# A change to a kernel

A Trainium2 kernel in Tile for eight cores. Each change is traced through the code before it is run; then its result is given, and at the end why.

## The inputs

From the reference program:

~~~python
D_MODEL = 1024
BATCH = 1
SEQ = 256
DEPTH = 2
CHUNK = 64
HEAD_DIM = 64
A_HEADS = 8
A_WIDTH = A_HEADS * HEAD_DIM
A_LEFT_CHUNKS = 8
A_BAND = (A_LEFT_CHUNKS + 1) * CHUNK
REL_CLIP = 256
POOL_WINDOWS = (2, 4, 8, 16)
POOL_GROUPS = 4
POOL_GROUP_DIM = 128
B_WIDTH = POOL_GROUPS * POOL_GROUP_DIM
C_HEADS = 4
C_QK_WIDTH = C_HEADS * 2 * HEAD_DIM
C_V_DIM = 2 * HEAD_DIM
C_WIDTH = C_HEADS * C_V_DIM
Q_BLOCK = 128
ROPE_THETA = 500000.0
ROPE_DIM = HEAD_DIM // 4
N_BRANCH = 3
IN_SIZES = [A_WIDTH] * 3 + [B_WIDTH] + [C_QK_WIDTH] * 2 + [C_WIDTH] + [D_MODEL] * N_BRANCH
D_IN = sum(IN_SIZES)
N_EXPERTS = 64
TOP_K = 8
N_GROUPS = 8
TOPK_GROUPS = 4
EXPERT_DIM = 256
ROUTED_SCALE = 2.5
DISPATCH_BLOCK = 128
DN_ALPHA = (2 * DEPTH) ** 0.25
DN_BETA = (8 * DEPTH) ** -0.25
LN_EPS = 1e-5
RMS_EPS = 1e-5
kernel_name = "hybrid_chunk_causal_moe_trunk"
_drawn_inputs = setup_float32
def setup_float32(seed: int = 0) -> dict:
    key = jax.random.key(0)
    ks = jax.random.split(key, 24)
    L, D, E, F = DEPTH, D_MODEL, N_EXPERTS, EXPERT_DIM
    def nrm(k, shape, scale):
        return jax.random.normal(k, shape, jnp.float32) * scale
    return {
        "x": nrm(ks[0], (BATCH, SEQ, D), 1.0),
        "w_in": nrm(ks[1], (L, D, D_IN), D ** -0.5),
        "rel_bias": nrm(ks[2], (L, A_HEADS, 2 * REL_CLIP + 1), 0.2),
        "pool_w": nrm(ks[3], (L, POOL_GROUPS, POOL_GROUP_DIM, POOL_GROUP_DIM), POOL_GROUP_DIM ** -0.5),
        "pool_scale": 1.0 + nrm(ks[4], (L, B_WIDTH), 0.05),
        "lambda_q1": nrm(ks[5], (L, HEAD_DIM), 0.1),
        "lambda_k1": nrm(ks[6], (L, HEAD_DIM), 0.1),
        "lambda_q2": nrm(ks[7], (L, HEAD_DIM), 0.1),
        "lambda_k2": nrm(ks[8], (L, HEAD_DIM), 0.1),
        "subln_g": 1.0 + nrm(ks[9], (L, C_V_DIM), 0.05),
        "w_branch_a": nrm(ks[10], (L, A_WIDTH, D), A_WIDTH ** -0.5),
        "w_branch_b": nrm(ks[11], (L, B_WIDTH, D), B_WIDTH ** -0.5),
        "w_branch_c": nrm(ks[12], (L, C_WIDTH, D), C_WIDTH ** -0.5),
        "w_out": nrm(ks[13], (L, D, D), D ** -0.5 * DN_BETA),
        "ln1_g": 1.0 + nrm(ks[14], (L, D), 0.05),
        "ln1_b": nrm(ks[15], (L, D), 0.02),
        "router_w": nrm(ks[16], (L, D, E), D ** -0.5),
        "router_bias": nrm(ks[17], (L, E), 0.01),
        "expert_w_gate_up": nrm(ks[18], (L, E, D, 2 * F), D ** -0.5),
        "expert_w_down": nrm(ks[19], (L, E, F, D), F ** -0.5 * DN_BETA),
        "shared_w_gate_up": nrm(ks[20], (L, D, 2 * F), D ** -0.5),
        "shared_w_down": nrm(ks[21], (L, F, D), F ** -0.5 * DN_BETA),
        "ln2_g": 1.0 + nrm(ks[22], (L, D), 0.05),
        "ln2_b": nrm(ks[23], (L, D), 0.02),
    }
def setup_float32(seed=0):
    import zlib
    import numpy as np
    out = dict(_drawn_inputs(seed))
    spreads = {}
    factors = {}
    for name, (base, spread) in spreads.items():
        noise = np.random.default_rng([zlib.crc32(name.encode()), seed]).standard_normal(out[name].shape)
        drawn = base * np.exp(spread * noise) if base else spread * noise
        out[name] = __import__('jax').numpy.asarray(drawn.astype(out[name].dtype))
    for name, factor in factors.items():
        out[name] = (out[name] * factor).astype(out[name].dtype)
    return out
def setup_inputs():
    return {k: jnp.asarray(v).astype(jnp.bfloat16) for k, v in setup_float32(0).items()}
~~~

## The kernel

This version passes the check below. Parts that the changes do not touch are left out, as marked.

~~~python
import numpy as np
import concourse.bass as bass
from concourse import mybir
BF = mybir.dt.bfloat16
F16 = mybir.dt.float16
F32 = mybir.dt.float32
ALU = mybir.AluOpType
ACT = mybir.ActivationFunctionType
AX = mybir.AxisListType
ALL = ("core_a", "core_b", "hbm")
GROUPS = [list(range(8))]
CAP = 4.9
ALPHA = 4 ** 0.25
NEG = -60000.0
def input_shard_spec():
    return {
        "rel_bias": (None, ALL, None),
        "pool_w": (None, ("core_a", "core_b"), None, "hbm"),
        "pool_scale": (None, ALL),
        "w_branch_a": (None, None, ALL),
        "w_branch_b": (None, None, ALL),
        "w_branch_c": (None, None, ALL),
        "expert_w_gate_up": (None, ALL, None, None),
        "expert_w_down": (None, ALL, None, None),
        "shared_w_down": (None, ALL, None),
    }
def _tables():
    p = np.arange(128)
    ident = np.eye(128)
    perm = np.zeros((128, 128))
    cos = np.ones((128, 256))
    sin = np.zeros((128, 256))
    inv = 500000.0 ** (-np.arange(0, 16, 2) / 16.0)
    ang = np.arange(256)[None, :] * inv[:, None]
    for c in (0, 64):
        for d in range(8):
            perm[c + d + 8, c + d] = -1.0
            perm[c + d, c + d + 8] = 1.0
            cos[c + d] = cos[c + d + 8] = np.cos(ang[d])
            sin[c + d] = sin[c + d + 8] = np.sin(ang[d])
# ... lines 41 to 53 left out
    iota = np.ones((128, 1)) * (np.arange(64) + 1)[None, :]
    common = np.concatenate([ident, perm, cos, sin, mrow, q2, blk, sel4, tri, np.ones((128, 128)), iota], 1)
    t = np.arange(256)
    per = []
# ... lines 58 to 68 left out
def kernel(tc, ins, outs):
    import contextlib
    with contextlib.ExitStack() as st:
        st.enter_context(tc.manual_schedule())
        _Kernel(tc, ins, outs, st).run()
class _Kernel:
    def __init__(self, tc, ins, outs, st):
        self.tc, self.ins, self.outs, self.nc = tc, ins, outs, tc.nc
        self.pool = st.enter_context(tc.sbuf_pool(name="sb", bufs=1))
        self.wp = st.enter_context(tc.sbuf_pool(name="wp", bufs=1))
        self.ep = st.enter_context(tc.sbuf_pool(name="ep", bufs=8))
        self.wk = st.enter_context(tc.sbuf_pool(name="wk", bufs=1))
        self.psum = st.enter_context(tc.psum_pool(name="ps", bufs=8))
        self.hist = []
        self.gate = None
        self.turn = 0
    def bank(self, name, dt=F32):
        return self.psum.tile([128, 512 if dt == F32 else 1024], dt, tag="b", name=name)
    def after(self, inst, prev, why):
        self.tc.add_manual_dep(inst, prev.name, mybir.DependencyInfo(mybir.DependencyClass.Sync, mybir.DependencyReason.DATA), reason=why)
    def load(self, out, in_, cap=CAP):
        d = self.nc.sync.dma_start(out=out, in_=in_).ins
        if self.gate is not None:
            self.after(d, self.gate, "exchange first")
            self.gate = None
        rows = 1
        for n in out.shape[:-1]:
# ... lines 96 to 105 left out
    def load_wz(self, l, depth, between=None):
        wz = self.wp.tile([128, 8, 1088], BF, name="wz", tag="wz")
        src = self.ins["w_in"][l].rearrange("(k p) c -> p k c", p=128)
        pid, hd = self.pid, self.hd
        def part(cols):
            for base, mul, w, o in cols:
                self.load(wz[:, :, o:o + w], src[:, :, bass.ds(mul + base, w)], depth)
        part(((2560, hd * 128, 128, 256), (2048, hd * 128, 128, 128),
              (0, pid * 64, 64, 0), (512, pid * 64, 64, 64)))
        if between is not None:
            between()
        part(((3072, hd * 128, 128, 448), (1024, pid * 64, 64, 384), (1536, hd * 128, 128, 576)))
        return wz, lambda a=0, b=3: part(((3584, pid * 128, 128, 704), (4608, pid * 128, 128, 832), (5632, pid * 128, 128, 960))[a:b])
    def load_bias(self, l, G, depth):
        rb = self.ins["rel_bias"][l, 0]
        for i in range(2):
            self.load(G[:, i, :], bass.AP(tensor=rb.tensor, offset=rb.offset + 1 + 128 * i, ap=[[1, 128], [1, 256]]), depth)
    def load_mixer_a(self, l, depth, G=None):
        wp, ins, load = self.wp, self.ins, self.load
        d = {}
        if G is None:
            G = wp.tile([128, 2, 256], BF, name="G", tag="G")
            self.load_bias(l, G, depth)
        d["G"] = G
        pw = d["pw"] = wp.tile([128, 64], BF, name="pw", tag="pw")
        load(pw[:], ins["pool_w"][l, 0], depth)
        psc = d["psc"] = wp.tile([128, 1], BF, name="psc", tag="psc")
        load(psc[64:128, :], ins["pool_scale"][l].rearrange("(d o) -> d o", o=1), depth)
        sg = d["sg"] = wp.tile([128, 1], BF, name="sg", tag="sg")
        load(sg[:], ins["subln_g"][l].rearrange("(d o) -> d o", o=1), depth)
        return d
    def load_mixer_b(self, l, d, depth):
        wp, ins, load = self.wp, self.ins, self.load
        wab = d["wab"] = wp.tile([128, 8, 128], BF, name="wab", tag="wab")
        wc = d["wc"] = wp.tile([128, 4, 128], BF, name="wc", tag="wc")
        load(wab[0:64], ins["w_branch_a"][l].rearrange("(r p) c -> p r c", p=64), depth)
        load(wab[64:128], ins["w_branch_b"][l].rearrange("(r p) c -> p r c", p=64), depth)
        def rest():
            load(wc[:], ins["w_branch_c"][l].rearrange("(r p) c -> p r c", p=128), depth)
# ... lines 145 to 147 left out
        if l == 0:
            wo = d["wo"] = self.wk.tile([128, 1024], BF, name="wo0", tag="fd")
            load(wo[:], ins["w_out"][l, bass.ds(self.pid * 128, 128), :], depth)
    def load_wo(self, l, d, depth):
        wo = d["wo"] = self.wp.tile([128, 8, 1024], BF, name="wo", tag="wo")
        s = self.ins["w_out"][l].rearrange("(r p) c -> p r c", p=128)
        for r in range(0, 8, 2):
            self.load(wo[:, r:r + 2, :], s[:, r:r + 2, :], depth)
    def load_router(self, l, d, depth):
        wp, ins, load = self.wp, self.ins, self.load
        rw = d["rw"] = wp.tile([128, 8, 64], BF, name="rw", tag="rw")
        load(rw[:], ins["router_w"][l].rearrange("(k p) c -> p k c", p=128), depth)
        rbb = d["rbb"] = wp.tile([32, 64], BF, name="rbb", tag="rbb")
        load(rbb[:], ins["router_bias"][l].partition_broadcast(32), depth)
    def load_shared(self, l, d, depth):
        wp, ins, load = self.wp, self.ins, self.load
        wsg = d["wsg"] = wp.tile([128, 8, 64], BF, name="wsg", tag="wsg")
        ssrc = ins["shared_w_gate_up"][l].rearrange("(k p) c -> p k c", p=128)
        for u in range(2):
            load(wsg[:, :, 32 * u:32 * u + 32], ssrc[:, :, bass.ds(self.pid * 32 + 256 * u, 32)], depth)
        wsd = d["wsd"] = wp.tile([32, 1024], BF, name="wsd", tag="wsd")
        load(wsd[:], ins["shared_w_down"][l], depth)
    def expert_parts(self, l, experts):
        def parts():
            for p in range(4):
                for e in (2 * p, 2 * p + 1):
                    s = self.ins["expert_w_gate_up"][l, e].rearrange("(k p) c -> p k c", p=128)
                    gu = experts[e][0] = self.ep.tile([128, 8, 512], BF, name="gu", tag="gu")
                    for h in range(2):
                        self.load(gu[:, 4 * h:4 * h + 4, :], s[:, 4 * h:4 * h + 4, :])
                        yield
                for e in (2 * p, 2 * p + 1):
                    experts[e][1] = self.ep.tile([128, 2, 1024], BF, name="dn", tag="dn")
                    self.load(experts[e][1][:], self.ins["expert_w_down"][l, e].rearrange("(k p) c -> p k c", p=128))
                    yield
        it, done = parts(), [0]
        def upto(n):
            while done[0] < min(n, 24):
                next(it)
                done[0] += 1
        return upto
    def layer_norm(self, t32, l, which, outs):
        nc, wk, V, mm = self.nc, self.wk, self.nc.vector, self.nc.tensor.matmul
        mv = self.mv
        jk = wk.tile([128, 256], F16, name="jk2", tag="at")
        nc.scalar.activation(jk[:], t32[:], ACT.Square, accum_out=mv[:, 1:2])
        pm = self.bank("pm")
        V.tensor_scalar_mul(mv[:, 2:3], mv[:, 0:1], -1.0)
        mm(pm[:, 0:3], lhsT=self.blk32[:], rhs=self.epsv[:], start=True, stop=False)
        self.warm(2)
        mm(pm[:, 0:3], lhsT=self.blk32[:], rhs=mv[:], start=False, stop=True)
        self.warm(3)
        var = wk.tile([128, 1], F32, name="var", tag="var")
        V.tensor_scalar(out=var[:], in0=pm[:, 0:1], scalar1=pm[:, 2:3], scalar2=pm[:, 1:2], op0=ALU.mult, op1=ALU.add)
        rstd = wk.tile([128, 1], F32, name="rstd", tag="rstd")
        nc.gpsimd.tensor_tensor(out=rstd[:], in0=var[:], in1=self.mhalf[:], op=ALU.pow)
        u = wk.tile([128, 256], F32, name="u", tag="u")
        V.scalar_tensor_tensor(out=u[:], in0=t32[:], scalar=pm[:, 0:1], in1=self.lnb[:, l, 2 * which, :], op0=ALU.subtract, op1=ALU.mult)
        for o in outs:
            V.scalar_tensor_tensor(out=o[:], in0=u[:], scalar=rstd[:], in1=self.lnb[:, l, 2 * which + 1, :], op0=ALU.mult, op1=ALU.add)
    def warm(self, n):
        b = self.bank("warm")
        for _ in range(n):
            g = self.nc.tensor.matmul(b[:], lhsT=self.zero[:, 0:128], rhs=self.zero[:], start=True, stop=True)
        return g.ins
    def collective(self, outs, sems=1):
        self.turn = 1 - self.turn
        return self.tc.collective(replica_groups=GROUPS, shared_outs=outs, sems=sems, stream=self.turn)
    def run(self):
        nc, tc, ins, pool, wk, bank = self.nc, self.tc, self.ins, self.pool, self.wk, self.bank
        V, S, mm = nc.vector, nc.scalar, nc.tensor.matmul
# ... lines 219 to 227 left out
        self.zero = pool.tile([128, 512], F16, name="zero")
        V.memset(self.zero[:], 0.0)
        self.warm(6)
        xf = ins["x"][0]
        xin = [wk.tile([128, 1024], BF, name=f"xin{i}", tag="ysl", bufs=2) for i in range(2)]
        identb = pool.tile([128, 128], BF, name="identb")
        tab = pool.tile([128, common.shape[1]], F16, name="tab")
        ptab = pool.tile([128, per.shape[2]], F16, name="ptab")
        xres0 = pool.tile([128, 256], BF, name="xres0")
        lamin = pool.tile([128, 4, 2, 64], BF, name="lamin")
        lnp = wk.tile([4, 2, 4, 256], BF, name="lnp", tag="ysb")
        S.dma_start(out=identb[:], in_=identb_d[:, :])
        nc.sync.dma_start(out=xin[0][:], in_=xf[0:128, :])
        S.dma_start(out=xin[1][:], in_=xf[128:256, :])
        S.dma_start(out=tab[:, 0:n1], in_=common_d[:, 0:n1])
        S.dma_start(out=ptab[:], in_=per_d[bass.ds(pid, 1)].rearrange("o p c -> (o p) c"))
        G0 = self.wp.tile([128, 2, 256], BF, name="G", tag="G")
# ... lines 245 to 256 left out
        experts = [[None, None] for _ in range(8)]
        more_experts = self.expert_parts(0, experts)
        o = 0
        cut = {}
        for nm, w in (("ident", 128), ("perm", 128), ("cos", 256), ("sin", 256), ("mrow", 192), ("q2", 128), ("blk", 128), ("sel4", 128), ("tri", 128), ("ones", 128), ("iota", 64)):
            cut[nm] = tab[:, o:o + w]
            o += w
        ident = cut["ident"]
        cosq, sinq, maskc, mg = ptab[:, 0:128], ptab[:, 128:256], ptab[:, 256:512], ptab[:, 512:1024]
        mv = self.mv = pool.tile([128, 3], F32, name="mv")
        mhalf = self.mhalf = pool.tile([128, 1], F32, name="mhalf")
        V.memset(mhalf[:], -0.5)
        epsv = self.epsv = pool.tile([128, 3], F32, name="epsv")
        V.memset(epsv[:], 0.0)
        V.memset(epsv[:, 1:2], 256e-5)
        xTc = wk.tile([128, 8, 256], BF, name="xT0", tag="xc")
        for i in range(2):
# ... lines 274 to 276 left out
            for a in range(2):
                (V.tensor_copy if a else S.copy)(
                    xTc[:, 4 * a:4 * a + 4, 128 * i:128 * i + 128],
                    pt[:, 512 * a:512 * a + 512].rearrange("p (c t) -> p c t", c=4))
            self.warm(2)
        lnb = self.lnb = pool.tile([128, 2, 4, 256], BF, name="lnb")
        lamv = pool.tile([128, 2], F32, name="lamv")
        blk32 = self.blk32 = pool.tile([128, 128], F32, name="blk32")
        sel4b = pool.tile([4, 128], BF, name="sel4b")
        LAM0 = [0.8 - 0.6 * float(np.exp(-0.3 * l)) for l in range(2)]
        def setup_lambda():
            lp = wk.tile([128, 2, 2, 64], F32, name="lp", tag="th", bufs=2)
            V.tensor_mul(lp[:], lamin[:, 0:4:2], lamin[:, 1:4:2])
            ls = pool.tile([128, 2, 2], F32, name="ls")
            V.tensor_reduce(out=ls[:], in_=lp[:], axis=AX.X, op=ALU.add)
            le = pool.tile([128, 2, 2], F32, name="le")
            S.activation(le[:], ls[:], ACT.Exp)
            V.tensor_sub(lamv[:], le[:, 0, :], le[:, 1, :])
            for l in range(2):
                V.tensor_scalar_add(lamv[:, l:l + 1], lamv[:, l:l + 1], LAM0[l])
        def setup_params():
            V.tensor_copy(blk32[:], cut["blk"])
            V.tensor_copy(sel4b[:], cut["sel4"][0:4, :])
            for l in range(2):
                for a in range(2):
                    pb = bank("pb")
                    mm(pb[:], lhsT=sel4b[:], rhs=lnp[:, l, 2 * a:2 * a + 2, :], start=True, stop=True)
                    S.copy(lnb[:, l, 2 * a:2 * a + 2, :].rearrange("p a f -> p (a f)"), pb[:])
        slot_q = lambda c: (c % 2) * 4 + c // 2
        xres = xres0
        xT = None
        for l in range(2):
            if l == 0:
                moving = lambda c: xTc[:, c, :]
                mine_q = lambda c: xTc[:, c, bass.ds(half * 128, 128)]
                r3 = lambda ap: ap
            else:
# ... lines 314 to 316 left out
                xTc = wk.tile([128, 8, 256], F16, name="xTc", tag="xc")
                for a in range(2):
                    (V.tensor_copy if a else nc.gpsimd.tensor_copy)(xTc[:].rearrange("p (j a) (r t) -> p a r j t", a=2, r=8)[:, a], xT[:, :, 4 * a:4 * a + 4, :])
            Y = wk.tile([128, 8, 384], F16, name="Y", tag="rx", bufs=2)
            with self.collective([Y[:]]) as cc:
                mt = wk.tile([128, 4096], F16, name="mt", tag="mt")
# ... lines 323 to 326 left out
                msg = wk.tile([128, 384], F16, name="msg", tag="msg")
                bkc, bq, bqk = bank("bkc"), bank("bq"), bank("bqk")
                for k in range(8):
                    g = mm(r3(bkc[:, 0:256]), lhsT=wz[:, k, 256:384], rhs=moving(k), start=k == 0, stop=k == 7)
                if l:
                    more_experts(3)
                for k in range(8):
                    mm(r3(bq[:, 0:128]), lhsT=wz[:, k, 128:256], rhs=mine_q(k), start=k == 0, stop=k == 7)
                kc = wk.tile([128, 256], F16, name="kc", tag="kc")
                S.copy(kc[:], bkc[:, 0:256])
                qc = wk.tile([128, 128], F16, name="qc", tag="qc")
                S.mul(qc[:], bq[:, 0:128], 0.125)
                if not l:
                    self.warm(4)
                for k in range(8):
                    mm(r3(bqk[:, 0:256]), lhsT=wz[:, k, 0:128], rhs=moving(k), start=k == 0, stop=k == 7)
                mm(bkc[:, 256:512], lhsT=cut["perm"], rhs=kc[:], start=True, stop=True)
                mm(bq[:, 128:256], lhsT=cut["perm"], rhs=qc[:], start=True, stop=True)
                kr = wk.tile([128, 256], F16, name="kr", tag="kr")
                k1 = wk.tile([128, 256], F16, name="k1", tag="k1")
                qr = wk.tile([128, 128], F16, name="qr", tag="qr")
                q1 = wk.tile([128, 128], F16, name="q1", tag="q1")
                V.tensor_mul(kr[:], kc[:], cut["cos"])
                V.tensor_mul(qr[:], qc[:], cosq)
                qa = wk.tile([64, 256], F16, name="qa", tag="qa")
                S.mul(qa[:], bqk[0:64, 0:256], 0.125)
                ka = wk.tile([64, 256], F16, name="ka", tag="ka")
                S.copy(ka[:], bqk[64:128, 0:256])
                V.tensor_mul(k1[:], bkc[:, 256:512], cut["sin"])
                V.tensor_add(kr[:], kr[:], k1[:])
                V.tensor_mul(q1[:], bq[:, 128:256], sinq)
                V.tensor_add(qr[:], qr[:], q1[:])
                def project_values():
                    for i in range(2):
                        bv = bank("bv")
                        for k in range(8):
                            mm(bv[:, 0:320], lhsT=xTc[:, k, 128 * i:128 * i + 128], rhs=wz[:, k, 384:704], start=k == 0, stop=k == 7)
                        S.copy(vt[:, i, :], bv[:, 0:320])
                def score():
                    G = mix["G"]
                    sC = [bank(f"sC{c}") for c in range(2)]
                    for c in range(2):
                        dst = sC[c][:, 0:256]
                        mm(dst, lhsT=qr[64 * c:64 * c + 64, :], rhs=kr[64 * c:64 * c + 64, :], start=True, stop=False)
                        mm(dst, lhsT=ident, rhs=maskc, start=False, stop=True)
                    sA = bank("sA")
                    for i in range(2):
                        n = 128 * (i + 1)
                        dst = sA[:, 256 * i:256 * i + n]
                        mm(dst, lhsT=qa[:, 128 * i:128 * i + 128], rhs=ka[:, 0:n], start=True, stop=False)
                        lo = 256 - n
                        mm(dst, lhsT=ident, rhs=G[:, i, lo:256][:, ::-1], start=False, stop=False)
                        mm(sA[:, 256 * i + n - 64:256 * i + n], lhsT=cut["mrow"][0:1, 0:128], rhs=cut["mrow"][0:1, 128:192], start=False, stop=True)
                    return sA, sC
                nmx = wk.tile([128, 4], F32, name="nmx", tag="nmx")
                sm = wk.tile([128, 4], F32, name="sm", tag="sm")
                rs = wk.tile([128, 4], F32, name="rs", tag="rs")
                def softmax(sA, sC):
                    for c in range(2):
                        V.tensor_reduce(out=nmx[:, 2 + c:3 + c], in_=sC[c][:, 0:256], axis=AX.X, op=ALU.max, negate=True)
                        S.activation(pC[:, c, :], sC[c][:, 0:256], ACT.Exp, bias=nmx[:, 2 + c:3 + c], accum_out=sm[:, 2 + c:3 + c])
                    for i in range(2):
                        n = 128 * (i + 1)
                        V.tensor_reduce(out=nmx[:, i:i + 1], in_=sA[:, 256 * i:256 * i + n], axis=AX.X, op=ALU.max, negate=True)
                        S.activation(pA[:, 128 * i:128 * i + n], sA[:, 256 * i:256 * i + n], ACT.Exp, bias=nmx[:, i:i + 1], accum_out=sm[:, i:i + 1])
                if l:
                    project_values()
                    sA, sC = score()
                    pmx = bank("pmx")
                    for i in range(2):
                        mm(pmx[:, 0:256], lhsT=vt[:, i, 192:320], rhs=mg[:, 256 * i:256 * i + 256], start=i == 0, stop=i == 1)
                    softmax(sA, sC)
                else:
                    self.warm(4)
                    sA, sC = score()
                    self.warm(3)
                    softmax(sA, sC)
                    setup_lambda()
                    project_values()
                    pmx = bank("pmx")
                    for i in range(2):
# ... lines 408 to 410 left out
                at = wk.tile([128, 256], F16, name="at", tag="at")
                V.scalar_tensor_tensor(out=at[:], in0=pC[:, 0, :], scalar=rs[:, 2:3], in1=pC[:, 1, :], op0=ALU.mult, op1=ALU.subtract)
                V.reciprocal(rs[:, 0:2], sm[:, 0:2])
                for i in range(2):
                    V.tensor_scalar_mul(pAn[:, 128 * i:128 * i + 128 * (i + 1)], pA[:, 128 * i:128 * i + 128 * (i + 1)], rs[:, i:i + 1])
                mx = wk.tile([128, 256], F16, name="mx", tag="mx")
                S.copy(mx[:], pmx[:, 0:256])
                last_gate = [None]
                def gates(b):
                    bg = bank("bg")
                    for k in range(8):
                        last_gate[0] = mm(r3(bg[:, 0:256]), lhsT=wz[:, k, 704 + 128 * b:832 + 128 * b], rhs=moving(k), start=k == 0, stop=k == 7)
                    return lambda: S.activation(gt[:, b, :], bg[:, 0:256], ACT.Tanh, scale=0.5)
                late = [gates(b) for b in range(2)] if l else []
                ptC = bank("ptC", F16)
                for n, blkin in enumerate((at[:, 0:128], at[:, 128:256])):
                    nc.tensor.transpose(ptC[:, n * 128:n * 128 + 128], blkin, ident)
                S.copy(pT[:, 384:640], ptC[:, 0:256])
                ptA = bank("ptA", F16)
                for n, blkin in enumerate((pAn[:, 0:128], pAn[:, 128:256], pAn[:, 256:384])):
                    nc.tensor.transpose(ptA[:, n * 128:n * 128 + 128], blkin, ident)
                V.tensor_copy(pT[:, 0:384], ptA[:, 0:384])
                oC = bank("oC")
                mm(oC[:, 0:128], lhsT=pT[:, 384:512], rhs=vt[:, 0, 64:192], start=True, stop=False)
                mm(oC[:, 0:128], lhsT=pT[:, 512:640], rhs=vt[:, 1, 64:192], start=False, stop=True)
                oA = bank("oA")
                mm(oA[0:64, 0:256], lhsT=vt[:, 0, 0:64], rhs=pT[:, 0:256], start=True, stop=False)
                mm(oA[0:64, 128:256], lhsT=vt[:, 1, 0:64], rhs=pT[:, 256:384], start=False, stop=True)
                pyb = bank("pyb")
                mm(pyb[64:128, 0:256], lhsT=mix["pw"][:], rhs=mx[:], start=True, stop=True)
                jk = wk.tile([128, 128], F16, name="jk", tag="jk")
                ms = wk.tile([128, 1], F32, name="ms", tag="ms")
# ... lines 443 to 445 left out
                sg32 = wk.tile([128, 1], F32, name="sg32", tag="sg32")
                V.tensor_scalar_mul(sg32[:], mix["sg"][:], 1.0 - LAM0[l])
                psc32 = wk.tile([128, 1], F32, name="psc32", tag="psc32")
                V.tensor_copy(psc32[64:128, :], mix["psc"][64:128, :])
                V.tensor_scalar_mul(msg[64:128, 0:256], pyb[64:128, 0:256], psc32[64:128, :])
                on = wk.tile([128, 128], F16, name="on", tag="on")
                V.tensor_scalar_mul(on[:], oC[:, 0:128], ms[:])
                S.copy(msg[0:64, 0:256], oA[0:64, 0:256])
                self.warm(3)
                poT = bank("poT", F16)
                nc.tensor.transpose(poT[:, 0:128], on[:], ident)
                V.tensor_scalar_mul(msg[:, 256:384], poT[:, 0:128], sg32[:])
                inc = cc.remote_dma_broadcast_einops(Y[:], msg[:], remote_sem=cc.sems[0], repeat="R p f -> S p R f")
                for b in range(2 if l else 0, 3):
                    late.append(gates(b))
                    if b == (2 if l else 0):
                        self.gate = last_gate[0].ins
                        if l == 0:
                            self.load_router(0, mix, CAP)
                            self.load_shared(0, mix, CAP)
                        more_experts(5 if l else 4)
                for f in late:
                    f()
                if l == 0:
                    setup_params()
                xa = wk.tile([128, 256], F32, name="xa", tag="xa")
                V.tensor_scalar_mul(xa[:], xres[:], ALPHA)
                self.warm(4)
                cc.wait_inc(cc.sems[0], inc, acquire=[Y[:]])
            part_out = l == 0
            if part_out:
                hr = wk.tile([128, 8, 256], F16, name="hr", tag="rx", bufs=2)
            else:
                hr = wk.tile([128, 8, 32], F16, name="M", tag="M", bufs=1)
            with self.collective([hr[:]]) as cc:
                bA, bB, bC = bank("bA"), bank("bB"), bank("bC")
                for r in range(8):
                    mm(bA[:, 0:256], lhsT=mix["wab"][0:64, r, :], rhs=Y[0:64, r, 0:256], start=r == 0, stop=r == 7)
                    mm(bB[:, 0:256], lhsT=mix["wab"][64:128, r, :], rhs=Y[64:128, r, 0:256], start=r == 0, stop=r == 7)
                for h in range(4):
                    mm(bC[:, 0:256].rearrange("p (a t) -> p a t", a=2), lhsT=mix["wc"][:, h, :], rhs=Y[:, 2 * h:2 * h + 2, 256:384], start=h == 0, stop=h == 3)
                for b, bk in enumerate((bA, bB, bC)):
                    V.scalar_tensor_tensor(out=ma[:, b, :], in0=gt[:, b, :], scalar=1.0, in1=bk[:, 0:256], op0=ALU.add, op1=ALU.mult)
                    if b == 1:
                        V.tensor_add(ma[:, 0, :], ma[:, 0, :], ma[:, 1, :])
                g = self.warm(4 if part_out else 7)
                mg_ = wk.tile([128, 256], F16, name="mgd", tag="mgd")
                gm_ = V.tensor_add(mg_[:], ma[:, 0, :], ma[:, 2, :])
                if part_out:
                    hsb = wk.tile([128, 2, 1024], F16, name="hsb", tag="ysb")
                    tot = 0
                    for i in range(2):
                        for n in range(2):
                            bo = bank("bo")
                            mm(bo[:], lhsT=mg_[:, i::2], rhs=mix["wo"][:, 512 * n:512 * n + 512], start=True, stop=True)
                            (S.copy if n else V.tensor_copy)(hsb[:, i, 512 * n:512 * n + 512], bo[:])
                        tot += cc.remote_dma_broadcast_einops(hr[64 * i:64 * i + 64], hsb[:, i, :], remote_sem=cc.sems[0],
                                                              rearrange="R (S t) (j f) -> S (j t) R f", sizes=dict(t=16, j=4))
                    g = self.warm(5)
                else:
                    tot = cc.remote_dma_broadcast_einops(hr[:], mg_[:], remote_sem=cc.sems[0], rearrange="R p (S t) -> S p R t")
                    g = gm_.ins
                self.gate = g
                more_experts(8)
                cc.wait_inc(cc.sems[0], tot, acquire=[hr[:]])
            x1t = wk.tile([128, 2, 1024], F16, name="x1t", tag="rx", bufs=2)
            wtok = wk.tile([128, 2, 8], F16, name="wtok", tag="wtok")
            with self.collective([x1t[:], wtok[:]], sems=2) as cc:
                bh = bank("bh")
                for r in range(8):
                    if part_out:
                        mm(bh[:, 0:256], lhsT=cut["q2"], rhs=hr[:, r, :], start=r == 0, stop=r == 7)
                    else:
                        for j in range(4):
                            mm(bh[32 * j:32 * j + 32, 0:256], lhsT=hr[:, r, :], rhs=mix["wo"][:, r, 256 * j:256 * j + 256], start=r == 0, stop=r == 7, tile_position=(0, 32 * j))
                t1 = wk.tile([128, 256], F32, name="t1", tag="t")
                V.scalar_tensor_tensor(out=t1[:], in0=bh[:, 0:256], scalar=0.5, in1=xa[:], op0=ALU.mult, op1=ALU.add, accum_out=mv[:, 0:1])
                x1 = wk.tile([128, 256], F32, name="x1", tag="x1")
                x1h = wk.tile([128, 256], F16, name="x1h", tag="x16")
                self.layer_norm(t1, l, 0, [x1h, x1])
                tot = 0
                for i in range(2):
                    tot += cc.remote_dma_broadcast_einops(x1t[:, i, :], x1h[i::2, :], remote_sem=cc.sems[0], repeat="R (j t) f -> S (R t) (j f)", sizes=dict(j=4))
                rbh = wk.tile([32, 64], F32, name="rbh", tag="rbh")
                nc.gpsimd.tensor_scalar_add(rbh[:], mix["rbb"][:], 0.5)
                x1l = wk.tile([128, 256], F16, name="x1l", tag="x1l")
                gx = V.tensor_sub(x1l[:], x1[:], x1h[:])
                ptx = bank("ptx", F16)
                x32 = wk.tile([128, 2, 256], F16, name="x32", tag="x32")
                for n, part in enumerate((x1h, x1l)):
                    for a in range(2):
                        nc.tensor.transpose(ptx[:, 256 * n + a * 128:256 * n + (a + 1) * 128], part[:, a * 128:(a + 1) * 128], ident)
                    g = (V.tensor_copy if n else S.copy)(x32[:, n, :], ptx[:, 256 * n:256 * n + 256])
                self.gate = gx.ins
                more_experts(10)
                blg = bank("blg")
                for n in range(2):
                    for c in range(8):
                        s = slot_q(c)
                        mm(blg[0:32, 0:64], lhsT=x32[:, n, 32 * s:32 * s + 32], rhs=mix["rw"][:, c, :], start=n + c == 0, stop=n + c == 8)
                rth = wk.tile([32, 64], F32, name="rth", tag="rth")
                S.activation(rth[:], blg[0:32, 0:64], ACT.Tanh, scale=0.5)
                ch = wk.tile([32, 64], F32, name="ch", tag="ch")
                V.scalar_tensor_tensor(out=ch[:], in0=rth[:], scalar=0.5, in1=rbh[:], op0=ALU.mult, op1=ALU.add)
                sc = wk.tile([32, 64], F32, name="sc", tag="sc")
                nc.gpsimd.tensor_scalar(out=sc[:], in0=rth[:], scalar1=0.5, scalar2=0.5, op0=ALU.mult, op1=ALU.add)
                g8 = wk.tile([32, 8, 8], F32, name="g8", tag="g8")
                for g in range(8):
                    V.max(out=g8[:, g, :], in_=ch[:, 8 * g:8 * g + 8])
                gs = wk.tile([32, 8], F32, name="gs", tag="gs")
                V.tensor_add(gs[:], g8[:, :, 0], g8[:, :, 1])
                gm = wk.tile([32, 8], F32, name="gm", tag="gm")
                V.max(out=gm[:], in_=gs[:])
                pen = wk.tile([32, 8], F32, name="pen", tag="pen")
                V.tensor_scalar(out=pen[:], in0=gs[:], scalar1=gm[:, 3:4], scalar2=1.0, op0=ALU.is_ge, op1=ALU.subtract)
                mk = wk.tile([32, 64], F32, name="mk", tag="mk")
                V.scalar_tensor_tensor(out=mk[:].rearrange("p (g e) -> p g e", g=8), in0=pen[:].unsqueeze(2).to_broadcast([32, 8, 8]), scalar=1e30,
                                       in1=ch[:].rearrange("p (g e) -> p g e", g=8), op0=ALU.mult, op1=ALU.add)
                t8 = wk.tile([32, 8], F32, name="t8", tag="t8")
                g = V.max(out=t8[:], in_=mk[:])
                ws = wk.tile([32, 64], F32, name="ws", tag="ws")
                wsum = wk.tile([32, 1], F32, name="wsum", tag="wsum")
                V.scalar_tensor_tensor(out=ws[:], in0=mk[:], scalar=t8[:, 7:8], in1=sc[:], op0=ALU.is_ge, op1=ALU.mult, accum_out=wsum[:])
                V.reciprocal(wsum[:], wsum[:])
                self.gate = g.ins
                more_experts(99)
                w16 = wk.tile([32, 64], F16, name="w16", tag="w16")
                V.tensor_scalar(out=w16[:], in0=ws[:], scalar1=wsum[:], scalar2=1.25, op0=ALU.mult, op1=ALU.mult)
                self.warm(1)
                totw = 0
                for i in range(2):
# ... lines 577 to 579 left out
            yr = wk.tile([128, 8, 256], F16, name="yr", tag="rx", bufs=2)
            with self.collective([yr[:]]) as cc:
                xTs = wk.tile([128, 8, 2, 128], F16, name="xTs", tag="xc")
                for h in range(2):
                    pt = bank("pt", F16)
                    for c in range(4):
                        for i in range(2):
                            nc.tensor.transpose(pt[:, (2 * c + i) * 128:(2 * c + i + 1) * 128], x1t[:, i, (4 * h + c) * 128:(4 * h + c + 1) * 128], ident)
                    S.copy(xTs[:, 4 * h:4 * h + 4].rearrange("p c i t -> p (c i t)"), pt[:])
                self.warm(3)
                mov1 = lambda c: xTs[:, c].rearrange("p i t -> p (i t)")
                bs = bank("bs")
                for c in range(8):
                    mm(bs[0:64, 0:256], lhsT=mix["wsg"][:, c, :], rhs=mov1(c), start=c == 0, stop=c == 7)
                ths = wk.tile([32, 256], F32, name="ths", tag="u")
                S.activation(ths[:], bs[0:32, 0:256], ACT.Tanh, scale=0.5)
                us = wk.tile([32, 256], F32, name="us", tag="xa")
                S.mul(us[:], bs[32:64, 0:256], 0.5)
                hs = wk.tile([32, 2, 128], F16, name="hs", tag="hs")
                self.warm(4)
                msk = wk.tile([128, 2, 8], F16, name="msk", tag="msk")
                g = V.tensor_single_scalar(out=msk[:], in_=wtok[:], scalar=0.0, op=ALU.is_gt)
                w32 = wk.tile([128, 2, 8], F32, name="w32", tag="w32")
                nc.gpsimd.tensor_copy(w32[:], wtok[:])
                bp = bank("bp")
                mm(bp[:, 0:8], lhsT=cut["tri"], rhs=msk[:, 0, :], start=True, stop=True)
                mm(bp[:, 8:16], lhsT=cut["tri"], rhs=msk[:, 1, :], start=True, stop=False)
                mm(bp[:, 8:16], lhsT=cut["ones"], rhs=msk[:, 0, :], start=False, stop=True)
                mm(bp[:, 16:24], lhsT=cut["ones"], rhs=msk[:, 0, :], start=True, stop=False)
                mm(bp[:, 16:24], lhsT=cut["ones"], rhs=msk[:, 1, :], start=False, stop=True)
                yb = [bank(f"yb{n}") for n in range(4)]
                posm = wk.tile([128, 2, 8], F32, name="posm", tag="posm")
                V.scalar_tensor_tensor(out=posm[:], in0=bp[:, 0:16].rearrange("p (i e) -> p i e", i=2), scalar=1.0, in1=msk[:], op0=ALU.add, op1=ALU.mult)
                sels, selws, xgs, ups, ysls = {}, {}, {}, {}, {}
                mo = wk.tile([128, 4096], F16, name="mo", tag="mt")
                def sel_stage(p):
                    sel = mo[:, 2048 + 256 * p:2304 + 256 * p].rearrange("p (i s) -> p i s", i=2)
                    for i in range(2):
                        for q in range(2):
                            e = 2 * p + q
                            V.tensor_scalar(out=sel[:, i, 64 * q:64 * q + 64], in0=cut["iota"], scalar1=posm[:, i, e:e + 1], scalar2=None, op0=ALU.is_equal)
                    sels[p] = sel
                def selw_stage(p):
                    sel = mo[:, 3072 + 256 * p:3328 + 256 * p].rearrange("p (i s) -> p i s", i=2)
                    for i in range(2):
                        for q in range(2):
                            e = 2 * p + q
                            nc.gpsimd.tensor_scalar(out=sel[:, i, 64 * q:64 * q + 64], in0=sels[p][:, i, 64 * q:64 * q + 64], scalar1=w32[:, i, e:e + 1], scalar2=None, op0=ALU.mult)
                    selws[p] = sel
                def gather_stage(p):
                    xg = mo[:, 1024 * (p % 2):1024 * (p % 2) + 1024].rearrange("p (c s) -> p c s", c=8)
                    for h in range(2):
                        bx = bank("bx")
                        for c in range(4):
                            for i in range(2):
                                mm(bx[:, 128 * c:128 * c + 128], lhsT=x1t[:, i, (4 * h + c) * 128:(4 * h + c + 1) * 128], rhs=sels[p][:, i, :], start=i == 0, stop=i == 1)
                        (V.tensor_copy if h else S.copy)(xg[:, 4 * h:4 * h + 4, :].rearrange("p c s -> p (c s)"), bx[:])
                    xgs[p] = xg
                def up_stage(p):
# ... lines 639 to 645 left out
                    th = wk.tile([128, 256], F32, name="th", tag="th", bufs=2)
                    S.activation(th[:], bh_[:, 0:256], ACT.Tanh, scale=0.5)
                    V.scalar_tensor_tensor(out=th[:], in0=th[:], scalar=1.0, in1=bh_[:, 0:256], op0=ALU.add, op1=ALU.mult)
                    ht = wk.tile([128, 2, 2, 64], F16, name="ht", tag="ht", bufs=2)
                    V.tensor_mul(ht[:].rearrange("p q f s -> p (q f s)"), th[:], bh_[:, 256:512])
                    ups[p] = ht
                def down_stage(p):
                    ht = ups[p]
                    ysl = wk.tile([128, 1024], F16, name="ysl", tag="ysl", bufs=2)
                    ysls[p] = ysl
                    bys = []
                    def drain(n):
                        if p == 3:
                            V.tensor_copy(ysl[:, 512 * n:512 * n + 256], bys[n][:, 0:256])
                            S.copy(ysl[:, 512 * n + 256:512 * n + 512], bys[n][:, 256:512])
                        else:
                            (S.copy if n else V.tensor_copy)(ysl[:, 512 * n:512 * n + 512], bys[n][:])
                    for n in range(2):
                        by = bank("by")
# ... lines 665 to 671 left out
                def scatter_stage(p):
                    for i in range(2):
                        for n in range(2):
                            mm(yb[2 * i + n][:], lhsT=swt[:, p, i, :], rhs=ysls[p][:, 512 * n:512 * n + 512], start=False, stop=p == 3)
# ... lines 676 to 682 left out
                mxc = wk.tile([128, 1], F32, name="mxc", tag="mxc")
                V.tensor_reduce(out=mxc[:], in_=bp[:, 16:24], axis=AX.X, op=ALU.max)
                mxi = wk.tile([128, 1], mybir.dt.int32, name="mxi", tag="mxi")
# ... lines 686 to 689 left out
                swt = wk.tile([128, 4, 2, 128], F16, name="swt", tag="swt")
# ... lines 691 to 697 left out
                for i in range(2):
                    for n in range(2):
                        mm(yb[2 * i + n][:], lhsT=hs[:, i, :], rhs=mix["wsd"][:, 512 * n:512 * n + 512], start=True, stop=False)
                bsw = bank("bsw", F16)
                for k in range(4):
                    for i in range(2):
                        nc.tensor.transpose(bsw[:, (2 * k + i) * 128:(2 * k + i + 1) * 128], selws[k][:, i, :], ident)
                S.copy(swt[:].rearrange("p a i t -> p (a i t)"), bsw[:])
                gather_stage(3)
                up_stage(2)
# ... lines 708 to 714 left out
                with tc.If(nmax > 64):
                    wov = wk.tile([128, 2, 8], F16, name="wov", tag="wov")
                    V.scalar_tensor_tensor(out=wov[:], in0=posm[:], scalar=64.5, in1=w32[:], op0=ALU.is_ge, op1=ALU.mult)
                    with tc.For_i(0, 8) as e:
                        we = wk.tile([128, 2, 1], F16, name="we", tag="we")
                        V.tensor_copy(we[:], wov[:, :, bass.ds(e, 1)])
                        bw = bank("bw")
                        for i in range(2):
                            mm(bw[:, 128 * i:128 * i + 128], lhsT=we[:, i, :].to_broadcast([128, 128]), rhs=ident, start=True, stop=True)
                        wb = wk.tile([128, 256], F16, name="wb", tag="wb")
                        S.copy(wb[:], bw[:, 0:256])
                        for f in range(2):
                            fg = wk.tile([128, 2, 8, 128], BF, name="fg", tag="ysb")
                            fd = wk.tile([128, 1024], BF, name="fd", tag="fd")
# ... lines 729 to 735 left out
                            fth = wk.tile([128, 256], F32, name="fth", tag="th", bufs=2)
# ... lines 737 to 739 left out
                            fh = wk.tile([128, 256], F16, name="fh", tag="ht", bufs=2)
# ... lines 741 to 746 left out
                ysb = wk.tile([128, 2, 1024], F16, name="ysb", tag="ysb", bufs=1)
                tot = 0
                for i in range(2):
                    for n in range(2):
                        (S.copy if n else V.tensor_copy)(ysb[:, i, 512 * n:512 * n + 512], yb[2 * i + n][:])
                    tot += cc.remote_dma_broadcast_einops(yr[64 * i:64 * i + 64], ysb[:, i, :], remote_sem=cc.sems[0],
                                                          rearrange="R (S t) (j f) -> S (j t) R f", sizes=dict(t=16, j=4))
                V.tensor_scalar_mul(x1[:], x1[:], ALPHA)
                g = self.warm(5)
                self.warm(6 if l else 7)
                if l == 0:
                    self.gate = g
                    more()
                    rest = self.load_mixer_b(1, mix_n, CAP)
# ... lines 761 to 763 left out
            if last:
                rx = wk.tile([128, 2, 1024], BF, name="xlast", tag="rx", bufs=2)
            else:
                rx = wk.tile([128, 8, 256], F16, name="xT", tag="rx", bufs=2)
            with self.collective([rx[:]], sems=1 + last) as cc:
                bt = bank("bt")
                for r in range(8):
                    g = mm(bt[:, 0:256], lhsT=cut["q2"], rhs=yr[:, r, :], start=r == 0, stop=r == 7)
                t2 = wk.tile([128, 256], F32, name="t2", tag="t")
                V.scalar_tensor_tensor(out=t2[:], in0=bt[:, 0:256], scalar=1.0, in1=x1[:], op0=ALU.mult, op1=ALU.add, accum_out=mv[:, 0:1])
                if not last:
                    x2 = wk.tile([128, 256], F32, name="x2", tag="x2")
                    x2h = wk.tile([128, 256], F16, name="x2h", tag="x16")
                    self.layer_norm(t2, l, 1, [x2h, x2])
                    pt = bank("ptx", F16)
                    for a in range(2):
                        nc.tensor.transpose(pt[:, a * 128:(a + 1) * 128], x2h[:, a * 128:(a + 1) * 128], ident)
                    xm = wk.tile([128, 256], F16, name="xm", tag="x32")
                    g = S.copy(xm[:], pt[:, 0:256])
                    self.warm(6)
                    inc = cc.remote_dma_broadcast_einops(rx[:], xm[:], remote_sem=cc.sems[0], repeat="R p f -> S p R f")
                    cc.wait_inc(cc.sems[0], inc, acquire=[rx[:]])
                    more_experts = self.expert_parts(1, experts_n)
                    self.gate = g.ins
                    rest()
                    self.load_wo(1, mix_n, CAP)
# ... lines 790 to 793 left out
                else:
                    xo = wk.tile([128, 256], BF, name="xo", tag="x16")
# ... lines 796 to 802 left out
~~~

## The check

Each version is built for the chip and then run in the instruction-level simulator with its race detector on. The run must end, and the outputs must be finite and agree with the reference within bounds. A version can fail by a data race, a semaphore race, a deadlock, NaN or inf, wrong values, a read of memory that it has not written, or a refusal by the build. The simulator fills memory that was never written with NaN and refuses most reads of bytes that still belong to an earlier tile. Tile gives a tile its slot at its first write; tiles of one tag take their slots in the order in which the code first writes them, while other ready work may be reordered; a deadlock over slots is found when the kernel is built. The race detector takes semaphore waits and drains, with what follows from them, as order. Queue order serves between TensorE's matmuls and transposes, except in the row-tile case below; on another engine it does not order a compute instruction's write after an earlier compute instruction's read, whatever the distance. It also counts as data races, when nothing orders them, two engines on one PSUM bank and 32-partition quadrant, reads included; two matmuls from different row tiles of one tiling mode into one bank and quadrant; and two Pool instructions in which different Q7 cores both read or both write the same 16 partitions, the cores being counted from each operand's start partition. A wait on an engine's compute instruction covers its earlier compute instructions. Most reads of SBUF or PSUM bytes last written under another tensor's name are refused, padding included.

## Change 1, to the kernel above

~~~diff
--- before.py
+++ after.py
@@ -294,9 +294,10 @@
             V.tensor_sub(lamv[:], le[:, 0, :], le[:, 1, :])
             for l in range(2):
                 V.tensor_scalar_add(lamv[:, l:l + 1], lamv[:, l:l + 1], LAM0[l])
-        def setup_params():
+        def setup_tables():
             V.tensor_copy(blk32[:], cut["blk"])
             V.tensor_copy(sel4b[:], cut["sel4"][0:4, :])
+        def setup_params():
             for l in range(2):
                 for a in range(2):
                     pb = bank("pb")
@@ -340,8 +341,9 @@
                     self.warm(4)
                 for k in range(8):
                     mm(r3(bqk[:, 0:256]), lhsT=wz[:, k, 0:128], rhs=moving(k), start=k == 0, stop=k == 7)
-                mm(bkc[:, 256:512], lhsT=cut["perm"], rhs=kc[:], start=True, stop=True)
-                mm(bq[:, 128:256], lhsT=cut["perm"], rhs=qc[:], start=True, stop=True)
+                    if k == 4:
+                        mm(bkc[:, 256:512], lhsT=cut["perm"], rhs=kc[:], start=True, stop=True)
+                        mm(bq[:, 128:256], lhsT=cut["perm"], rhs=qc[:], start=True, stop=True)
                 kr = wk.tile([128, 256], F16, name="kr", tag="kr")
                 k1 = wk.tile([128, 256], F16, name="k1", tag="k1")
                 qr = wk.tile([128, 128], F16, name="qr", tag="qr")
@@ -356,8 +358,8 @@
                 V.tensor_add(kr[:], kr[:], k1[:])
                 V.tensor_mul(q1[:], bq[:, 128:256], sinq)
                 V.tensor_add(qr[:], qr[:], q1[:])
-                def project_values():
-                    for i in range(2):
+                def project_values(part=(0, 1)):
+                    for i in part:
                         bv = bank("bv")
                         for k in range(8):
                             mm(bv[:, 0:320], lhsT=xTc[:, k, 128 * i:128 * i + 128], rhs=wz[:, k, 384:704], start=k == 0, stop=k == 7)
@@ -390,8 +392,9 @@
                         V.tensor_reduce(out=nmx[:, i:i + 1], in_=sA[:, 256 * i:256 * i + n], axis=AX.X, op=ALU.max, negate=True)
                         S.activation(pA[:, 128 * i:128 * i + n], sA[:, 256 * i:256 * i + n], ACT.Exp, bias=nmx[:, i:i + 1], accum_out=sm[:, i:i + 1])
                 if l:
-                    project_values()
+                    project_values((0,))
                     sA, sC = score()
+                    project_values((1,))
                     pmx = bank("pmx")
                     for i in range(2):
                         mm(pmx[:, 0:256], lhsT=vt[:, i, 192:320], rhs=mg[:, 256 * i:256 * i + 256], start=i == 0, stop=i == 1)
@@ -421,7 +424,7 @@
                     for k in range(8):
                         last_gate[0] = mm(r3(bg[:, 0:256]), lhsT=wz[:, k, 704 + 128 * b:832 + 128 * b], rhs=moving(k), start=k == 0, stop=k == 7)
                     return lambda: S.activation(gt[:, b, :], bg[:, 0:256], ACT.Tanh, scale=0.5)
-                late = [gates(b) for b in range(2)] if l else []
+                late = [gates(0)] if l else []
                 ptC = bank("ptC", F16)
                 for n, blkin in enumerate((at[:, 0:128], at[:, 128:256])):
                     nc.tensor.transpose(ptC[:, n * 128:n * 128 + 128], blkin, ident)
@@ -456,9 +459,9 @@
                 nc.tensor.transpose(poT[:, 0:128], on[:], ident)
                 V.tensor_scalar_mul(msg[:, 256:384], poT[:, 0:128], sg32[:])
                 inc = cc.remote_dma_broadcast_einops(Y[:], msg[:], remote_sem=cc.sems[0], repeat="R p f -> S p R f")
-                for b in range(2 if l else 0, 3):
+                for b in range(l, 3):
                     late.append(gates(b))
-                    if b == (2 if l else 0):
+                    if b == l:
                         self.gate = last_gate[0].ins
                         if l == 0:
                             self.load_router(0, mix, CAP)
@@ -467,10 +470,11 @@
                 for f in late:
                     f()
                 if l == 0:
-                    setup_params()
+                    setup_tables()
                 xa = wk.tile([128, 256], F32, name="xa", tag="xa")
                 V.tensor_scalar_mul(xa[:], xres[:], ALPHA)
-                self.warm(4)
+                if l:
+                    self.warm(2)
                 cc.wait_inc(cc.sems[0], inc, acquire=[Y[:]])
             part_out = l == 0
             if part_out:
@@ -488,7 +492,10 @@
                     V.scalar_tensor_tensor(out=ma[:, b, :], in0=gt[:, b, :], scalar=1.0, in1=bk[:, 0:256], op0=ALU.add, op1=ALU.mult)
                     if b == 1:
                         V.tensor_add(ma[:, 0, :], ma[:, 0, :], ma[:, 1, :])
-                g = self.warm(4 if part_out else 7)
+                if part_out:
+                    setup_params()
+                else:
+                    self.warm(7)
                 mg_ = wk.tile([128, 256], F16, name="mgd", tag="mgd")
                 gm_ = V.tensor_add(mg_[:], ma[:, 0, :], ma[:, 2, :])
                 if part_out:
@@ -532,17 +539,16 @@
                 gx = V.tensor_sub(x1l[:], x1[:], x1h[:])
                 ptx = bank("ptx", F16)
                 x32 = wk.tile([128, 2, 256], F16, name="x32", tag="x32")
+                blg = bank("blg")
                 for n, part in enumerate((x1h, x1l)):
                     for a in range(2):
                         nc.tensor.transpose(ptx[:, 256 * n + a * 128:256 * n + (a + 1) * 128], part[:, a * 128:(a + 1) * 128], ident)
-                    g = (V.tensor_copy if n else S.copy)(x32[:, n, :], ptx[:, 256 * n:256 * n + 256])
-                self.gate = gx.ins
-                more_experts(10)
-                blg = bank("blg")
-                for n in range(2):
+                    (V.tensor_copy if n else S.copy)(x32[:, n, :], ptx[:, 256 * n:256 * n + 256])
                     for c in range(8):
                         s = slot_q(c)
                         mm(blg[0:32, 0:64], lhsT=x32[:, n, 32 * s:32 * s + 32], rhs=mix["rw"][:, c, :], start=n + c == 0, stop=n + c == 8)
+                self.gate = gx.ins
+                more_experts(10)
                 rth = wk.tile([32, 64], F32, name="rth", tag="rth")
                 S.activation(rth[:], blg[0:32, 0:64], ACT.Tanh, scale=0.5)
                 ch = wk.tile([32, 64], F32, name="ch", tag="ch")
~~~

### Trace

1. The diff, hunk by hunk.
 - `setup_params` splits: `setup_tables` writes `blk32` and `sel4b`; `setup_params` keeps four `pb` banks and the `lnb` copies.
 - The two `perm` matmuls (banks `bkc`, `bq`) move inside the `bqk` loop, after k = 4.
 - `project_values` takes `part`; at l = 1, part 0 stays before `score` and part 1 follows it (banks `bv`).
 - At l = 1 only `gates(0)` is early; `range(l, 3)` and `b == l` follow after the broadcast.
 - `setup_tables` replaces `setup_params` before the first wait; `warm(4)` becomes `warm(2)` at l = 1 only.
 - `setup_params` replaces `warm(4)` in the second collective at l = 0; `warm(7)` loses its `g`.
 - `blg` matmuls interleave with the `ptx` transposes; the gate and `more_experts(10)` follow them.

2. The `perm` matmuls. For k = 0..4 the PE adds into `bqk[:, 0:256]`, then writes `bkc[:, 256:512]` and `bq[:, 128:256]` with start=True, then adds k = 5..7. Does a start=True inside an open group destroy the partial sum? The Trainium skill's PSUM page says that a first matmul clears bits over its own 2 KiB bank and written quadrants only. `bkc`, `bq` and `bqk` are three tiles of the bank-sized tag "b", so the bits of `bqk` stay set and k = 5 adds. The closed groups in `bkc[:, 0:256]` and `bq[:, 0:128]` receive no further matmul.

3. The same place for collisions. `S.copy(kc[:], bkc[:, 0:256])` reads the bank that the `perm` matmul writes. That matmul has `rhs=kc[:]`, so the PE needs the finished copy; `qc` orders `bq` likewise. `V.tensor_mul(k1[:], bkc[:, 256:512], ...)` comes after the write by data. Could the stall at k = 4 make a cycle? `S.copy` and `S.mul` need only the `bkc` and `bq` groups, both issued before the `bqk` loop. ScalarE needs nothing of `bqk` until `qa`, which it issues after `qc`. No cycle exists.

4. Splitting `project_values`. The trips are i = 0 alone, `score()`, then i = 1. `vt[:, 0, :]` and `vt[:, 1, :]` are both written before `pmx` reads `vt[:, i, 192:320]` in code order, and the `oC` and `oA` reads are later still. In the l = 0 branch the default `(0, 1)` gives both trips. Banks in first-write order at l = 1 are `bkc`, `bq`, `bqk`, `bv`, `sC0`, `sC1`, `sA`, `bv`: eight tiles, as before, only reordered. `pmx` is the ninth and can take the slot of `bkc`, whose last reader is the `k1` multiply; that multiply depends on nothing after `pmx`. The softmax, which frees `sC` and `sA`, is issued after `pmx` but is not needed by it. Both halves of `vt` therefore have their writer ahead of every reader.

5. Gates at l = 1. Coverage: `late = [gates(0)]`, then b = 1, 2 give three closures in order 0, 1, 2, and `gt` gets all three parts before `ma` reads them. At l = 0, b = 0, 1, 2 as before. At b == l `last_gate[0]` is already set, by `gates(1)` or `gates(0)`, so `self.gate` is a real instruction.

6. Is there a slot deadlock with the held `bg`? Its reader `f()` comes late. From `bg0` the first writes are `bg0`, `ptC`, `ptA`, `oC`, `oA`, `pyb`, the warm bank, `poT`: eight tiles. In the strictest rotation `bg1` would need the slot of `bg0`, hence the `Tanh` of gate 0 on ScalarE. ScalarE's earlier work ends with the `msg[0:64]` copy, and none of it waits for `bg1` or `bg2`. ScalarE reaches `late[0]`, frees the slot, and the PE continues. `bg2` would then take the slot of `ptC`, read long before by `S.copy(pT[:, 384:640], ...)`. With allocation from free slots it is easier still.

7. The split of `setup_params`. `sel4b` and `blk32` are written once at l = 0 before the first wait. `lnb` is written in the second collective of l = 0; its first reader is `layer_norm(t1, 0, 0, ...)` in the third collective. `part_out = l == 0`, so it runs exactly once. `blk32` precedes its reader too.

8. Does the later use of `lnp` meet another tile's bytes? `lnp` has tag "ysb" with one buffer; the next tile of that tag is `hsb`. `setup_params()` stands before `hsb` is made, so the four `pb` matmuls read `lnp` before the first write of `hsb` in code order, and that write waits for them through the slot release. Between the old and new position the printed code makes no "ysb" tile. A deadlock would need those matmuls to depend on `hsb`; they need `sel4b`, `lnp` and a bank. The operands are BF times BF, 4 partitions, 512 columns into one bank, as before.

9. Banks there: `bA`, `bB`, `bC`, four `pb`, then the first `bo` make eight. The second `bo` takes the slot of `bA`, read by the first `scalar_tensor_tensor` on VectorE, which waits for no `bo`. The `pb` tiles are drained by `S.copy` into `lnb`, needing nothing later. The first `bo` needs `mg_`, a VectorE add over already complete `ma` parts.

10. The dropped `g` of `warm`. In the l = 0 branch `g = self.warm(5)` follows before `self.gate = g`; at l = 1 `g = gm_.ins` does. In the router hunk `g` is later the loop index and then `V.max(t8)`, and the gate there is `gx.ins`, unchanged. Removed warm matmuls only write a bank that nobody reads, so no wait for data goes with them.

11. The router interleave. For n = 0 two transposes write `ptx[:, 0:256]`, `S.copy` fills `x32[:, 0]`, and c = 0..7 accumulate in `blg`. For n = 1 the transposes write `ptx[:, 256:512]`. Do they spoil the open `blg` group? They clear bits only in the bank of `ptx`. start holds only at n + c == 0, stop only at 1 + 7 == 8, so all sixteen accumulate. Does the n = 1 transpose collide with the ScalarE read of `ptx`? The intervening n = 0 matmuls read `x32[:, 0]`, so the copy has ended. That is stricter than before.

12. Could `rw` or the slots block there? `blg`'s tile call moved up, but its first write still follows that of `ptx`. `rw` loads are issued ahead of this collective at l = 0, gated on `gates(0)`; the l = 1 load is not in the printed lines, but the old code also needed it before `blg`. `more_experts(10)` keeps its place among the loads and its gate `gx`, which does not depend on `blg`.

13. Weighing. No unordered access, missing writer, bank clash or cycle was found, and the sums keep the same terms and order. The riskiest new access is the later read of `lnp` under the shared tag "ysb", closed by `setup_params()` standing before the first write of `hsb`; next is the held `bg0`, closed by `late[0]` needing only its own bank. Left-out lines such as those making `vt` and `gt` remain a small doubt. The version is expected to pass.

Verdict before the run: it passes the check (chance of passing: 90 in 100).

### Result

The version passed the check.

## Why change 1 passed

A near version deadlocked:

~~~text
concourse.bass_interp.DeadlockException: Deadlock detected!
Tile hsb_475 (needed by I-478, InstTensorCopy from kernel.py::500) is waiting for a slot of tag 'ysb' of pool 'wk' (bufs=1); all of that tag's slots are held by lnp_134.
If the tiles on a line above must be live at the same time, raise bufs= for their tag or give some of them another tag.
Core 0, ins I-482, InstRemoteDMABroadcastHostgenTriggerAnt from kernel.py::501 deadlocked waiting for instruction I-481, InstTensorCopy from kernel.py::500 to complete in instruction I-482
[cut]
~~~

From that version to this one (the hunks that bear on the fault; 7 others are left out):

~~~diff
--- before.py
+++ after.py
@@ -488,5 +493,8 @@
                     if b == 1:
                         V.tensor_add(ma[:, 0, :], ma[:, 0, :], ma[:, 1, :])
-                g = self.warm(4 if part_out else 7)
+                if part_out:
+                    setup_params()
+                else:
+                    self.warm(7)
                 mg_ = wk.tile([128, 256], F16, name="mgd", tag="mgd")
                 gm_ = V.tensor_add(mg_[:], ma[:, 0, :], ma[:, 2, :])
@@ -501,7 +509,5 @@
                         tot += cc.remote_dma_broadcast_einops(hr[64 * i:64 * i + 64], hsb[:, i, :], remote_sem=cc.sems[0],
                                                               rearrange="R (S t) (j f) -> S (j t) R f", sizes=dict(t=16, j=4))
-                    g = self.warm(2)
-                    setup_params()
-                    self.warm(1)
+                    g = self.warm(5)
                 else:
                     tot = cc.remote_dma_broadcast_einops(hr[:], mg_[:], remote_sem=cc.sems[0], rearrange="R p (S t) -> S p R t")
~~~

The change holds because `lnp` and `hsb` share a single slot, and every reader of `lnp` is now written before the first write of `hsb`. `lnp` is made with `tag="ysb"` in pool `wk` (bufs=1), and its only printed readers are the four matmuls in `setup_params`, `rhs=lnp[:, l, 2 * a:2 * a + 2, :]`. The new call under `if part_out:` stands before `hsb = wk.tile([128, 2, 1024], F16, name="hsb", tag="ysb")`. Those matmuls need nothing from `hsb`, so `lnp` can be released and the first `hsb` copy can start.

The near version called `setup_params()` between `g = self.warm(2)` and `self.warm(1)`, after the copies into `hsb` and the broadcasts. Its message says `hsb_475`, needed by I-478, waits for a slot of tag 'ysb' held by `lnp_134`. The slot could not be freed before readers that the code places after that same write; the broadcast I-482, waiting for the copy I-481, is a consequence.

The deciding rule is that a tile's first write waits while its tag's only slot is held, and that under `tc.manual_schedule()` everything written after it on its engine waits behind it: in the near version the `sel4b` copy in `setup_params`, which the readers of `lnp` need. A slot also stays held until the earlier tile's last access. Moving the call from behind the broadcasts to ahead of `hsb` removes the cycle.

On a chip. No chip run of this version is shown, and a pass in the simulator leaves that open.

The trace in hindsight. The forecast was right. Step 8 decided it: it named the shared tag "ysb", its one buffer and the place of `setup_params()` before `hsb`, which is the cycle the near version's message shows.

The recounts agree: eight banks in steps 4, 6 and 9, and sixteen `blg` matmuls with start at 0 and stop at 8 in step 11. Step 12 leaned on unprinted lines for the l = 1 load of `rw`, and the makers of `vt` and `gt` were also unprinted. The pass settles those doubts, and the bank-slot worry over the held `bg0` in step 6, for the simulator.

To carry over. When a setup call that reads a tile of a single-buffer tag is moved, check that all its reads still stand in the code before the first write of the next tile of that tag.
